# A change to a kernel

A Trainium2 kernel in raw Bass. Each change is traced through the code before it is run; then its result is given, and at the end why.

## The inputs

From the reference program:

~~~python
D_MODEL = 2048
BATCH = 1
SEQ = 256
DEPTH = 1
EPS = 1e-6
ROPE_THETA = 10000.0
Q_BLOCK = 128
MLA_HEADS = 8
MLA_Q_RANK = 768
MLA_KV_RANK = 512
MLA_NOPE = 128
MLA_ROPE = 64
MLA_V = 128
MLA_QK = MLA_NOPE + MLA_ROPE
DIFF_HEADS = 8
DIFF_HD = 64
DIFF_VD = 2 * DIFF_HD
PEER_HEADS = 8
PEER_NKEYS = 128
PEER_EXPERTS = PEER_NKEYS * PEER_NKEYS
PEER_QDIM = 256
PEER_HALF = PEER_QDIM // 2
PEER_TOPK = 16
PEER_CHUNK = 128
OFF_CQ = 0
OFF_CKV = OFF_CQ + MLA_Q_RANK
OFF_KR = OFF_CKV + MLA_KV_RANK
OFF_DQ = OFF_KR + MLA_ROPE
OFF_DK = OFF_DQ + DIFF_HEADS * 2 * DIFF_HD
OFF_DV = OFF_DK + DIFF_HEADS * 2 * DIFF_HD
OFF_GATE = OFF_DV + DIFF_HEADS * DIFF_VD
IN_COLS = OFF_GATE + 2 * D_MODEL
DEPTH_2 = 2
RET_HEADS = 4
RET_HEAD_DIM = D_MODEL // 2 // RET_HEADS
RET_WIDTH = RET_HEADS * RET_HEAD_DIM
CONV_WIDTH = D_MODEL - RET_WIDTH
CONV_K = 3
RET_CHUNK = 128
EVEN_IN = 4 * RET_WIDTH + 4 * CONV_WIDTH
ATTN_HEAD_DIM = 64
ATTN_Q_HEADS = D_MODEL // ATTN_HEAD_DIM
WINDOW = 128
def setup_inputs(seed=0):
    out = dict(first_inputs(seed))
    for name, value in second_inputs(seed + 1).items():
        if name != "x":
            out[name + "_2"] = value
    return out
def setup_inputs(seed=0):
    import zlib
    import numpy as np
    out = dict(_drawn_inputs(seed))
    spreads = {}
    factors = {'b_gate': 4.206,
     'g_cq': 5.305,
     'g_ckv': 3.95,
     'od_norm_w_2': 8.0,
     'od_q_norm_w_2': 8.0,
     'od_k_norm_w_2': 8.0,
     'od_sinks_2': 56.242}
    for name, (base, spread) in spreads.items():
        noise = np.random.default_rng([zlib.crc32(name.encode()), seed]).standard_normal(out[name].shape)
        drawn = base * np.exp(spread * noise) if base else spread * noise
        out[name] = __import__('jax').numpy.asarray(drawn.astype(out[name].dtype))
    for name, factor in factors.items():
        out[name] = (out[name] * factor).astype(out[name].dtype)
    return out
~~~

## The kernel

This version passes the check below. Parts that the changes do not touch are left out, as marked.

~~~python
from contextlib import ExitStack
import concourse.bass as bass
from concourse import mybir
import numpy as np
P = 128
T = 256
D = 2048
F32, F32R, U32 = mybir.dt.float32, mybir.dt.float32r, mybir.dt.uint32
ALU, ACT, AX = mybir.AluOpType, mybir.ActivationFunctionType, mybir.AxisListType
EPS = 1e-6
RAW_SLOTS = 4
SPLIT_SLOTS = 2
BLOCK = 1024
W = 512
# ... lines 15 to 23 left out
AH, AKV, AD = 32, 4, 64
# ... lines 25 to 27 left out
FIRST = {}
_n = 0
for _name, _count in STREAM:
    FIRST[_name] = _n
    _n += _count
N_BLOCKS = _n
GEMMS = {"w_narrow": (1, 8), "w_att": (8, 8), "w_gate": (8, 8), "w_uq": (3, 3), "w_ukv": (4, 2), "w_oa": (4, 4),
         "w_ob": (4, 4), "w_out": (4, 8), "w_qp": (4, 8), "w_ein": (16, 8), "w_eout": (4, 8), "w_oin": (9, 8),
         "w_oout": (4, 8)}
# ... lines 37 to 42 stand in the diff
    FIRST_CHUNK[_name] = _n
    _n += GEMMS[_name][0] if _name in GEMMS else (N_EXPERT_TILES if _name == "w_u" else 0)
class Count:
    def __init__(self):
        self.n = 0
    def next(self, k=1):
        self.n += k
        return self.n
def build(nc, a, out, x2_dram, gates_dram):
    with ExitStack() as ctx:
        def sb(name, cols, dt=F32):
            return ctx.enter_context(nc.sbuf_tensor(name, [P, cols], dt))
        def sem(name):
            return ctx.enter_context(nc.semaphore(name))
        raw = [sb(f"raw{s}", BLOCK) for s in range(RAW_SLOTS)]
# ... lines 58 to 64 left out
        ident = sb("ident", P)
        iota = sb("iota", P)
        iota16 = sb("iota16", 16)
        row_t = sb("row_t", T)
        col_t = sb("col_t", T)
        gate_t = sb("gate_t", T)
        one_row = sb("one_row", 4 * P)
        one_col = sb("one_col", 4 * P)
        w_hi = [sb(f"w_hi{s}", T, F32R) for s in range(2)]
        w_lo = [sb(f"w_lo{s}", T, F32R) for s in range(2)]
        eps = sb("eps", 1)
# ... lines 76 to 84 stand in the diff
            n = 1
            for s in shape:
                n *= s
            o = int(kb * 256)
            v = hall[:, o:o + n]
            if len(shape) == 2:
                v = v.rearrange("p (a b) -> p a b", a=shape[0])
            if len(shape) == 3:
                v = v.rearrange("p (a b c) -> p a b c", a=shape[0], b=shape[1])
            return v
        X = at(0, 2, D)
# ... lines 96 to 98 left out
        DD = at(26.5, 2, 3072)
# ... lines 100 to 103 left out
        O_D = DD[:, :, 0:1024]
        SQ_D = at(94.5, 2, 1024)
        O1 = at(115.5, 2, 1024)
        JUNK = at(115.5, 2048)
# ... lines 108 to 124 left out
        QPT = at(50.5, 16, T)
        KEYS = at(67, 2, NKEYS)
# ... lines 127 to 146 left out
        GALL = at(0, N_EXPERT_TILES, T)
# ... lines 148 to 155 left out
        ST = [at(104 + 1.5 * k, 384) for k in range(2)]
# ... lines 157 to 159 left out
        G_FINAL = at(16, 2048)
        ZT = at(16, 8, T + 2)
        CONVW = at(123, 3, 8)
        P3 = at(16, 2, 4608)
        T3 = at(52, 20, T)
        K3 = at(72, 2, 512)
# ... lines 166 to 177 stand in the diff
        bank = [ctx.enter_context(nc.psum_tensor(f"bank{b}", [P, 512], F32)) for b in range(8)]
        raw_loaded = [sem(f"raw_loaded{s}") for s in range(RAW_SLOTS)]
        hi_ready = sem("hi_ready")
        lo_ready = sem("lo_ready")
        block_used = sem("block_used")
        chunk_out = sem("chunk_out")
        turned = sem("turned")
        turn_hi = sem("turn_hi")
        turn_out = sem("turn_out")
        side = [sem(f"side{k}") for k in range(12)]
        dve_step = sem("dve_step")
        act_step = sem("act_step")
        norm_in = sem("norm_in")
        norm_root = sem("norm_root")
        tm_ready = sem("tm_ready")
        region_free = sem("region_free")
        act_in = sem("act_in")
        act_out = sem("act_out")
        x2_saved = sem("x2_saved")
        out_saved = sem("out_saved")
        att = [{n: sem(f"att{k}_{n}") for n in ("scores", "masked", "exp", "turned", "taken", "pv", "out")}
               for k in range(3)]
        score_mm = sem("score_mm")
        score_out = sem("score_out")
        onehot = sem("onehot")
        gates_staged = sem("gates_staged")
        gates_saved = [sem(f"gates_saved{g}") for g in range(2)]
        stage_free = sem("stage_free")
        gates_back = [sem(f"gates_back{g}") for g in range(2)]
        gates_used = sem("gates_used")
        gated = sem("gated")
        whi_ready = sem("whi_ready")
# ... lines 210 to 215 stand in the diff
        conv_ready = sem("conv_ready")
        conv_hi = sem("conv_hi")
        pair_mm = sem("pair_mm")
        block = ctx.enter_context(nc.Block())
        @block.sync
        def _(sp):
            def load(name, b, i, per):
                g = FIRST[name] + b
                width = a[name].shape[2]
                if i is None:
                    if g >= RAW_SLOTS:
                        sp.wait_ge(lo_ready, g - RAW_SLOTS + 1)
                    src = a[name][b]
                else:
# ... lines 230 to 236 stand in the diff
                if n > head:
                    with sp.Fori(0, (n - head) // RAW_SLOTS) as i:
                        for s in range(RAW_SLOTS):
                            load(name, head + s, i, RAW_SLOTS)
        @block.gpsimd
        def _(gp):
            def load(dst, src, k):
                gp.dma_start(dst, src).then_inc(side[k], 16)
            def row(name, dst, k, lo_=0, n=None):
                v = a[name]
                n = v.shape[1] if n is None else n
                gp.dma_start(dst, v[:, lo_:lo_ + n].to_broadcast([P, n])).then_inc(side[k], 16)
# ... lines 249 to 285 left out
            gp.wait_ge(block_used, FIRST["w_v"] + 2 * (N_EXPERT_TILES - 4))
# ... lines 287 to 298 left out
            load(COS3, a["cos64"], 9)
            load(SIN3, a["sin64"], 9)
            load(BAND, a["band"], 9)
            gp.wait_ge(region_free, freed.next())
            gp.dma_start(out.rearrange("(t p) d -> p t d", p=P), X3).then_inc(out_saved, 16)
            gp.wait_ge(out_saved, 16)
        SIDE_N = {10: 16, 11: 16, 0: 32, 1: 96, 2: 48, 3: 32, 4: 32, 5: 32, 6: 64, 7: 16, 8: 16, 9: 96}
        def mla_unit(h):
# ... lines 307 to 331 stand in the diff
        def cols(v, k):
            return [v[:, t, k * 128:k * 128 + 128] for t in range(2)]
        TURNS = {
            "h1": [cols(X, k) for k in range(16)],
            "lat": [cols(CQV, k) for k in range(6)] + [[CQV[:, t, 832 + k * 128:960 + k * 128] for t in range(2)]
                                                       for k in range(4)],
# ... lines 338 to 356 left out
        def pairs(name):
            v = TURNS[name]
            return [v[k:k + 2] for k in range(0, len(v), 2)]
        @block.tensor
        def _(pe):
            turns = Count()
            ready = Count()
            def turn_pair(pair):
                n = turns.next()
                if n > 2:
                    pe.wait_ge(turn_out, n - 2)
                dst = bank[4 + n % 2]
                for k, tile in enumerate(pair):
                    for t in range(2):
                        mm = pe.transpose(dst[:, k * T + t * P:k * T + t * P + P], tile[t], ident[:, :])
                mm.then_inc(turned, 1)
            def turn(name, first=0):
                for pair in pairs(name)[first:]:
                    turn_pair(pair)
            def gemm_chunk(name, c, i, body, k0=0, width=W, beside=None, slot=0):
# ... lines 377 to 382 left out
                for q in range(nb):
# ... lines 384 to 389 left out
                    for kk in range(2):
# ... lines 391 to 393 left out
                        for t in range(2):
# ... lines 395 to 398 left out
                            mm = pe.matmul(acc, xl, h_[:, s], start=False, stop=last)
# ... lines 400 to 402 left out
            def gemm(name, k0=0, head=0, tail=0, beside=None):
                n, nb = GEMMS[name]
                loops = (n - head - tail) // 2 if n >= 8 else 0
                for c in range(head):
                    gemm_chunk(name, c, None, 0, k0)
                if loops:
                    with pe.Fori(0, loops) as i:
                        for c in range(2):
                            gemm_chunk(name, head + c, i, 2, k0)
                for c in range(head + 2 * loops, n):
                    slot = (c - (n - tail)) * nb
                    gemm_chunk(name, c, None, 0, k0, W, beside if slot >= 0 else None, slot)
            def attention_steps(k):
                A, s = ATT[k], att[k]
                U = A["units"]
                def scores(u):
                    nb = len(A["score_banks"])
                    if u >= nb:
                        pe.wait_ge(s["masked"], u - nb + 1)
                    dst = bank[A["score_banks"][u % nb]]
                    qk = U[u]["qk"]
                    for o, q0, k0, n in ((0, 0, 0, 128), (128, 128, 0, 256)):
                        for j, (q, kk) in enumerate(qk):
                            mm = pe.matmul(dst[:, o:o + n], q[:, q0:q0 + 128], kk[:, k0:k0 + n], start=j == 0,
                                           stop=j == len(qk) - 1)
                    mm.then_inc(s["scores"], 1)
                def turn_probs(u):
                    pe.wait_ge(s["exp"], u + 1)
                    nb = len(A["turn_banks"])
                    if u >= nb:
                        pe.wait_ge(s["taken"], u - nb + 1)
                    dst = bank[A["turn_banks"][u % nb]]
                    S = A["S"][u % 3]
                    for j, o in enumerate((0, 129, 257)):
                        mm = pe.transpose(dst[:, j * P:j * P + P], S[:, o:o + 128], ident[:, :])
                    mm.then_inc(s["turned"], 1)
                def values(u):
# ... lines 440 to 446 stand in the diff
                return scores, turn_probs, values
            def attention(k):
                scores, turn_probs, values = attention_steps(k)
                n = len(ATT[k]["units"])
                for step in range(n + 3):
                    if step < n:
                        scores(step)
                    if 2 <= step < n + 2:
                        turn_probs(step - 2)
                    if step >= 3:
                        values(step - 3)
            pe.wait_ge(side[0], SIDE_N[0])
            pe.wait_ge(tm_ready, ready.next())
            turn("h1")
            pe.wait_ge(turn_out, turns.n)
            gemm_chunk("w_narrow", 0, None, 0, width=320)
            gemm("w_att", head=2)
            scores, turn_probs, values = attention_steps(1)
            def beside_gate(slot):
                if slot == 16:
                    pe.wait_ge(tm_ready, ready.next())
                if 16 <= slot < 24:
                    turn_pair(pairs("diff")[slot - 16])
                if slot == 25:
                    pe.wait_ge(turn_out, turns.n)
# ... lines 472 to 591 left out
            def ret_scores(h):
# ... lines 593 to 596 left out
                for o, k0, q0, n in ((0, 0, 0, 256), (256, 128, 128, 128)):
                    for j in range(2):
                        mm = pe.matmul(bank[4 + h % 2][:, o:o + n], T2[:, 8 + 2 * h + j, k0:k0 + 128],
                                       T2[:, 2 * h + j, q0:q0 + n], start=j == 0, stop=j == 1)
                mm.then_inc(ret_mm, 1)
            def ret_values(h):
# ... lines 603 to 605 left out
                s, dst = ST[h % 2], bank[6 + h % 2]
# ... lines 607 to 609 left out
                pe.matmul(dst[:, 256:512], s[:, 256:384], v[1], start=False, stop=True).then_inc(ret_o, 1)
            def beside_ein(slot):
                if slot in (13, 40, 70):
                    pe.wait_ge(tm_ready, ready.next())
# ... lines 614 to 621 left out
                if 40 <= slot < 44:
                    turn_pair(pairs("conv_z")[slot - 40])
                if 70 <= slot < 74:
                    turn_pair(pairs("conv_g")[slot - 70])
            gemm("w_ein", tail=10, beside=beside_ein)
            pe.wait_ge(tm_ready, ready.next())
            turn("even")
            pe.wait_ge(tm_ready, ready.next())
            gemm("w_eout")
# ... lines 631 to 645 stand in the diff
            gemm("w_oout")
        @block.scalar
        def _(act):
            steps = Count()
            turns = Count()
            norms = Count()
            norms.next()
            gives = Count()
            def done(ins):
                ins.then_inc(act_step, 1)
                act.wait_ge(act_step, steps.next())
            def split(b, i=None, per=0, width=BLOCK):
# ... lines 658 to 660 left out
                if i is None:
                    act.wait_ge(raw_loaded[s], 16 * (b // RAW_SLOTS + 1))
                    if b >= SPLIT_SLOTS:
                        act.wait_ge(block_used, b - SPLIT_SLOTS + 1)
                else:
                    act.wait_ge(raw_loaded[s], i * (16 * per // RAW_SLOTS) + 16 * (b // RAW_SLOTS + 1))
                    act.wait_ge(block_used, i * per + (b - SPLIT_SLOTS + 1))
                act.activation(hi[d][:, 0:width], raw[s][:, 0:width], ACT.Copy).then_inc(hi_ready, 1)
            def gemm(name, tail=0, beside=None):
                n, nb = GEMMS[name]
                width = 640 if name == "w_narrow" else BLOCK
                loops = (n - tail) // 2 if n >= 8 else 0
                b0 = FIRST[name] + 1
                if loops:
                    with act.Fori(0, loops) as i:
                        for q in range(2 * nb):
                            split(b0 + q, i, 2 * nb)
                for q in range(2 * loops * nb, n * nb):
                    split(b0 + q, width=width if q < n * nb - 1 else BLOCK)
                    if beside is not None and q >= (n - tail) * nb:
                        beside(q - (n - tail) * nb)
            def turn_split(name, k0=0):
                for j, pair in enumerate(pairs(name)):
                    n = turns.next()
                    act.wait_ge(turned, n)
                    dst = xt_hi_t[:, (k0 + 2 * j) * T:(k0 + 2 * j + len(pair)) * T]
                    act.activation(dst, bank[4 + n % 2][:, 0:len(pair) * T], ACT.Copy).then_inc(turn_hi, 1)
            def norm(src, n):
                for t in range(2):
                    act.wait_ge(norm_in, norms.next())
                    done(act.activation(at_junk[:, 0:n], src[:, t], ACT.Square, accum_out=ss[:, t:t + 1]))
                    done(act.activation(root[:, t:t + 1], ss[:, t:t + 1], ACT.Sqrt, bias=eps[:, 0:1], scale=1.0 / n))
                    act.sem_inc(norm_root, 1)
            def group_root(src, dst, n):
                act.wait_ge(norm_in, norms.next())
                act.activation(dst, src, ACT.Sqrt, bias=eps[:, 0:1], scale=1.0 / n).then_inc(norm_root, 1)
            def attention_steps(k):
                A, s = ATT[k], att[k]
                U = A["units"]
                def exp(u):
                    act.wait_ge(s["masked"], u + 1)
# ... lines 702 to 708 stand in the diff
                    act.wait_ge(s["turned"], u + 1)
                    if u >= 2:
                        act.wait_ge(s["pv"], u - 1)
                    src = bank[A["turn_banks"][u % len(A["turn_banks"])]]
                    act.activation(A["PT"][u % 2], src[:, 0:384], ACT.Copy).then_inc(s["taken"], 1)
                return exp, take
            def attention(k):
                exp, take = attention_steps(k)
                n = len(ATT[k]["units"])
                for step in range(n + 2):
                    if step < n:
                        exp(step)
                    if step >= 2:
                        take(step - 2)
            at_junk = JUNK
            act.wait_ge(norm_in, 1)
# ... lines 725 to 729 left out
            exp, take = attention_steps(1)
            def beside_gate(slot):
                if slot == 14:
                    act.wait_ge(act_in, gives.next())
# ... lines 734 to 840 left out
            def silu(v, n):
                act.wait_ge(chunk_out, n + 1)
                act.activation(v, v, ACT.Silu).then_inc(act_out, 1)
# ... lines 844 to 850 left out
            for pair in pairs("ret") + pairs("conv_z") + pairs("conv_g"):
                turns.next()
            gemm("w_ein", tail=10, beside=beside_ein)
            silu(P2[:, :, 3584:4096], FIRST_CHUNK["w_ein"] + 15)
            act.wait_ge(conv_ready, 8)
            act.activation(xt_hi_t[:, 8 * T:16 * T], T2[:, 8:16].rearrange("p a b -> p (a b)"), ACT.Copy)\
               .then_inc(conv_hi, 1)
            turn_split("even")
            gemm("w_eout")
# ... lines 860 to 882 stand in the diff
        def _(dve):
            steps = Count()
            turns = Count()
            roots = Count()
            gives = Count()
            def done(ins):
                ins.then_inc(dve_step, 1)
                dve.wait_ge(dve_step, steps.next())
            def split(b, i=None, per=0, width=BLOCK):
# ... lines 892 to 898 left out
                dve.tensor_tensor(lo[d][:, 0:width], raw[s][:, 0:width], hi[d][:, 0:width].bitcast(F32), ALU.subtract)\
                   .then_inc(lo_ready, 1)
            def gemm(name, take, head=0, tail=0, beside=None):
                n, nb = GEMMS[name]
                width = 640 if name == "w_narrow" else BLOCK
                loops = (n - head - tail) // 2 if n >= 8 else 0
                def chunk(c, i):
                    b = FIRST[name] + 1 + c * nb
                    g = FIRST_CHUNK[name] + c
                    for q in range(nb):
                        split(b + q, i, 2 * nb, width if q < nb - 1 else BLOCK)
                        if c >= n - tail and i is None:
                            beside((c - (n - tail)) * nb + q)
                    if i is None:
                        dve.wait_ge(block_used, b + nb - 1)
                    else:
                        dve.wait_ge(block_used, i * (2 * nb) + (b + nb - 1))
                    for t in range(2):
                        ins = take(c, i, t, bank[2 * (g % 2) + t])
                    ins.then_inc(chunk_out, 1)
                for c in range(head):
                    chunk(c, None)
                if loops:
                    with dve.Fori(0, loops) as i:
                        for c in range(2):
                            chunk(head + c, i)
                for c in range(head + 2 * loops, n):
                    chunk(c, None)
            def span(c, i, o=0):
                return slice(o + c * W, o + c * W + W) if i is None else bass.ds(i * (2 * W) + (o + c * W), W)
            def copy_to(dst):
                return lambda c, i, t, acc: dve.tensor_copy(dst[:, t, span(c, i)], acc[:, :])
# ... lines 931 to 937 left out
            def turn_take(name, dst, j):
                k = len(pairs(name)[j])
                n = turns.next()
                dve.wait_ge(turned, n)
                dve.tensor_copy(dst[:, 2 * j:2 * j + k].rearrange("p a b -> p (a b)"), bank[4 + n % 2][:, 0:k * T])\
                   .then_inc(turn_out, 1)
            def turn_plain(name, dst, first=0):
                for j in range(first, len(pairs(name))):
                    turn_take(name, dst, j)
            n_hi = Count()
            def ready():
                dve.sem_inc(tm_ready, 1)
            def norm(src, dst, gain, ask=True, ask_next=False):
                if ask:
                    dve.sem_inc(norm_in, 2)
                for t in range(2):
# ... lines 954 to 957 left out
                    if ask_next:
                        dve.sem_inc(norm_in, 1)
            def rope(src, dst, n, d, cos, sin, scratch):
                h = d // 2
                rot = scratch[:, 0:n * d].rearrange("p (n d) -> p n d", n=n)
# ... lines 963 to 970 left out
            def heads(v, n):
                return v.rearrange("p (n d) -> p n d", n=n)
            def attention_steps(k):
                A, s = ATT[k], att[k]
                U = A["units"]
                def mask(u):
                    S, sink = A["S"][u % 3], U[u]["sink"]
                    dve.wait_ge(s["scores"], u + 1)
                    if u >= 3:
                        dve.wait_ge(s["turned"], u - 2)
# ... lines 981 to 1004 stand in the diff
                        else:
                            ins = dve.tensor_scalar(o[t], acc, rsum[:, j + t:j + t + 1], None, ALU.mult)
                    ins.then_inc(s["out"], 1)
                return mask, take
            def attention(k):
                mask, take = attention_steps(k)
                n = len(ATT[k]["units"])
                for step in range(n + 3):
                    if step < n:
                        mask(step)
                    if step >= 3:
                        take(step - 3)
                dve.wait_ge(att[k]["out"], n)
            done(dve.memset(eps[:, :], EPS))
            dve.sem_inc(norm_in, 1)
            for t in range(2):
                dve.wait_ge(side[10 + t], SIDE_N[10 + t])
                dve.sem_inc(norm_in, 1)
            split(0, width=640)
            dve.wait_ge(side[0], SIDE_N[0])
            norm(X, X, G1, ask=False)
            ready()
            dve.sem_inc(region_free, 1)
# ... lines 1028 to 1035 left out
            mul = lambda v, w: dve.tensor_tensor(v, v, w, ALU.mult)
            mask, take = attention_steps(1)
            def beside_gate(slot):
# ... lines 1039 to 1041 left out
                if slot < 12:
                    t, part = divmod(slot, 6)
# ... lines 1044 to 1307 left out
            def beside_ein(slot):
# ... lines 1309 to 1396 left out
                if slot == 77:
                    dve.wait_ge(act_out, gives.next())
# ... lines 1399 to 1404 left out
            dve.wait_ge(act_out, gives.next())
# ... lines 1406 to 1411 left out
            dve.wait_ge(turn_out, turns.n)
            ready()
            add_x3 = lambda c, i, t, acc: dve.tensor_tensor(X3[:, t, span(c, i)], acc[:, :], X3[:, t, span(c, i)],
                                                            ALU.add)
            dve.sem_inc(region_free, 1)
            gemm("w_eout", add_x3)
            dve.wait_ge(chunk_out, FIRST_CHUNK["w_oin"])
            dve.sem_inc(norm_in, 2)
            dve.wait_ge(side[8], SIDE_N[8])
# ... lines 1421 to 1484 stand in the diff
            dve.wait_ge(chunk_out, FIRST_CHUNK["w_oout"] + 4)
            dve.sem_inc(region_free, 1)
def _blocks(w, width=W):
    k, n = w.shape
    v = w.reshape(k // 256, 2, P, n // width, width).transpose(3, 0, 2, 1, 4)
    return np.ascontiguousarray(v).reshape(-1, P, 2 * width)
def _chunks(blocks, order):
    return np.ascontiguousarray(blocks.reshape(len(order), -1, P, BLOCK)[order]).reshape(-1, P, BLOCK)
def _rope_tables(d, full):
    inv = (np.float32(10000.0) ** (-np.arange(0, d, 2, dtype=np.float32) / np.float32(d))).astype(np.float32)
    ang = (np.arange(T, dtype=np.float32)[:, None] * inv[None, :]).astype(np.float32)
    cos, sin = np.cos(ang).astype(np.float32), np.sin(ang).astype(np.float32)
    if full:
        cos, sin = np.concatenate([cos, cos], 1), np.concatenate([-sin, sin], 1)
# ... lines 1499 to 1551 left out
~~~

## The check

Each version is built for the chip and then run in the instruction-level simulator with its race detector on. The run must end, and the outputs must be finite and agree with the reference within bounds. A version can fail by a data race, a semaphore race, a deadlock, NaN or inf, wrong values, a read of memory that it has not written, or a refusal by the build. The simulator fills memory that was never written with NaN and refuses most reads of bytes that still belong to an earlier tile. The race detector takes semaphore waits and drains, with what follows from them, as order. Queue order serves between TensorE's matmuls and transposes, except in the row-tile case below; on another engine it does not order a compute instruction's write after an earlier compute instruction's read, whatever the distance. It also counts as data races, when nothing orders them, two engines on one PSUM bank and 32-partition quadrant, reads included; two matmuls from different row tiles of one tiling mode into one bank and quadrant; and two Pool instructions in which different Q7 cores both read or both write the same 16 partitions, the cores being counted from each operand's start partition. A wait on an engine's compute instruction covers its earlier compute instructions. Most reads of SBUF or PSUM bytes last written under another tensor's name are refused, padding included.

## Change 1, to the kernel above

~~~diff
--- before.py
+++ after.py
@@ -37,6 +37,7 @@
 N_EXPERT_TILES = 128
 EVEN_ORDER = [0, 1, 2, 3, 4, 5, 10, 11, 12, 13, 8, 9, 14, 15, 6, 7]
 ROUTE_TILES, GATE_TILES = 48, 64
+OIN_ORDER = [4, 0, 1, 2, 3, 5, 6, 7, 8]
 FIRST_CHUNK = {}
 _n = 0
 for _name, _ in STREAM:
@@ -76,9 +77,9 @@
         ss = sb("ss", 2)
         root = sb("root", 16)
         rstd = sb("rstd", 16)
-        nmax = sb("nmax", 8)
-        sums = sb("sums", 8)
-        rsum = sb("rsum", 8)
+        nmax = sb("nmax", 16)
+        sums = sb("sums", 16)
+        rsum = sb("rsum", 16)
         lam = sb("lam", 4)
         ss2 = sb("ss2", 16)
         def at(kb, *shape):
@@ -166,12 +167,15 @@
         QN, KN, SINKS = at(76, 64), at(76.25, 64), at(76.5, 32)
         COS3, SIN3 = at(76.75, 2, 64), at(77.25, 2, 64)
         BAND = at(78, 384)
-        SQ3 = at(80, 2, 2304)
-        S_3 = [at(80 + 1.625 * k, 386) for k in range(3)]
-        PT_3 = [at(85 + 1.5 * k, 384) for k in range(2)]
+        SQ3, ROT3 = at(80, 2, 512), at(84, 2, 512)
+        S_3 = [at(114 + 1.625 * k, 386) for k in range(3)]
+        PT_3 = [at(119 + 1.5 * k, 384) for k in range(2)]
+        COSQ, SINQ = at(122, 2, 64), at(122.5, 2, 64)
+        COSK, SINK = at(123, 2, 64), at(123.5, 2, 64)
         SS3 = sb("ss3", 72)
         RT3 = sb("rt3", 72)
         RS3 = sb("rs3", 72)
+        ss3, rt3, rs3 = [v[:, :].rearrange("p (t n) -> p t n", t=2) for v in (SS3, RT3, RS3)]
         O3 = at(98, 2, D)
         H3 = at(98, 2, D)
         GAIN3 = at(114, D)
@@ -210,6 +214,8 @@
         wlo_ready = sem("wlo_ready")
         ret_mm = sem("ret_mm")
         sq_ready = sem("sq_ready")
+        qk_turned = sem("qk_turned")
+        qk_taken = sem("qk_taken")
         ret_s = sem("ret_s")
         ret_o = sem("ret_o")
         ret_out = sem("ret_out")
@@ -230,7 +236,17 @@
                     sp.wait_ge(lo_ready, i * per + (g - RAW_SLOTS + 1))
                     src = a[name][i * per + b]
                 sp.dma_start(raw[g % RAW_SLOTS][:, 0:width], src).then_inc(raw_loaded[g % RAW_SLOTS], 16)
+            def load_oin(b):
+                g = FIRST["w_oin"] + b
+                nb = GEMMS["w_oin"][1]
+                sp.wait_ge(lo_ready, g - RAW_SLOTS + 1)
+                sp.dma_start(raw[g % RAW_SLOTS][:, :], a["w_oin"][OIN_ORDER[b // nb] * nb + b % nb])\
+                  .then_inc(raw_loaded[g % RAW_SLOTS], 16)
             for name, n in STREAM:
+                if name == "w_oin":
+                    for b in range(n):
+                        load_oin(b)
+                    continue
                 head = n if n < 16 else n % RAW_SLOTS
                 for b in range(head):
                     load(name, b, None, 0)
@@ -307,25 +323,31 @@
             r = slice(64 * (h % 2), 64 * (h % 2) + 64)
             return dict(qk=[(TT[:, h], TT[:, 12 + h]), (TT[r, 8 + h // 2], TT[r, 20])],
                         v=[KV[:, t, h * 256 + 128:h * 256 + 256] for t in range(2)],
-                        o=[O1[:, t, h * 128:h * 128 + 128] for t in range(2)], add=False, vd=128, sink=None)
+                        o=[O1[:, t, h * 128:h * 128 + 128] for t in range(2)], add=False, vd=128, sink=None,
+                        norm=None)
         def diff_unit(u):
             h, w = u // 2, u % 2
             r = slice(64 * w, 64 * w + 64)
             return dict(qk=[(TT_D[r, h], TT_D[r, 8 + h])],
                         v=[DD[:, t, 2048 + h * 128:2048 + h * 128 + 128] for t in range(2)],
-                        o=[O_D[:, t, h * 128:h * 128 + 128] for t in range(2)], add=w == 1, vd=128, sink=None)
+                        o=[O_D[:, t, h * 128:h * 128 + 128] for t in range(2)], add=w == 1, vd=128, sink=None,
+                        norm=None)
         def swa_unit(h):
             r = slice(64 * (h % 2), 64 * (h % 2) + 64)
             g = h // (AH // AKV)
             return dict(qk=[(T3[r, h // 2], T3[r, 16 + g])],
                         v=[P3[:, t, 2304 + g * 64:2304 + g * 64 + 64] for t in range(2)],
-                        o=[O3[:, t, h * 64:h * 64 + 64] for t in range(2)], add=False, vd=64, sink=h)
+                        o=[O3[:, t, h * 64:h * 64 + 64] for t in range(2)], add=False, vd=64, sink=h,
+                        norm=[RS3[:, 36 * t + h:36 * t + h + 1] for t in range(2)])
         ATT = [dict(units=[mla_unit(h) for h in range(H)], scale=MLA_SCALE, mask=CAUSAL, S=S_1, PT=PT_1,
-                    score_banks=(0, 1), turn_banks=(2, 3)),
+                    score_banks=(0, 1), turn_banks=(2, 3), value_banks=(6, 7), value_step=0),
                dict(units=[diff_unit(u) for u in range(2 * H)], scale=DIFF_SCALE, mask=CAUSAL, S=S_D, PT=PT_D,
-                    score_banks=(4,), turn_banks=(5,)),
-               dict(units=[swa_unit(h) for h in range(AH)], scale=float(AD) ** -0.5, mask=BAND, S=S_3, PT=PT_3,
-                    score_banks=(0, 1), turn_banks=(2, 3))]
+                    score_banks=(4,), turn_banks=(5,), value_banks=(6, 7), value_step=0),
+               dict(units=[swa_unit(h) for h in range(AH)], scale=None, mask=BAND, S=S_3, PT=PT_3,
+                    score_banks=(4,), turn_banks=(5,), value_banks=(6, 6), value_step=128)]
+        def values_at(A, u):
+            o = A["value_step"] * (u % 2)
+            return bank[A["value_banks"][u % 2]][:, o:o + 2 * A["units"][u]["vd"]]
         def seg(S, qb, sink):
             o, n = (0, 128) if qb == 0 else (129, 256)
             return S[:, o:o + n + (1 if sink else 0)]
@@ -440,7 +462,7 @@
                     pe.wait_ge(s["taken"], u + 1)
                     if u >= 2:
                         pe.wait_ge(s["out"], u - 1)
-                    pt, dst, vd, v = A["PT"][u % 2], bank[6 + u % 2], U[u]["vd"], U[u]["v"]
+                    pt, dst, vd, v = A["PT"][u % 2], values_at(A, u), U[u]["vd"], U[u]["v"]
                     pe.matmul(dst[:, 0:vd], pt[:, 0:128], v[0], start=True, stop=True)
                     pe.matmul(dst[:, vd:2 * vd], pt[:, 128:256], v[0], start=True, stop=False)
                     pe.matmul(dst[:, vd:2 * vd], pt[:, 256:384], v[1], start=False, stop=True).then_inc(s["pv"], 1)
@@ -631,15 +653,36 @@
             pe.wait_ge(tm_ready, ready.next())
             turn("h4")
             pe.wait_ge(turn_out, turns.n)
+            scores, turn_probs, values = attention_steps(2)
+            qk_turns = Count()
+            def turn_qk(pair):
+                n = qk_turns.next()
+                if n > 1:
+                    pe.wait_ge(qk_taken, n - 1)
+                for k, tile in enumerate(pair):
+                    for t in range(2):
+                        mm = pe.transpose(bank[7][:, k * T + t * P:k * T + t * P + P], tile[t], ident[:, :])
+                mm.then_inc(qk_turned, 1)
             def beside_oin(slot):
-                if slot == 26:
-                    pe.wait_ge(tm_ready, ready.next())
-                if slot >= 26:
-                    turn_pair(pairs("swa")[slot - 26])
-            gemm("w_oin", tail=4, beside=beside_oin)
-            turn("swa", first=6)
-            pe.wait_ge(turn_out, turns.n)
-            attention(2)
+                if slot in (14, 15):
+                    if slot == 14:
+                        pe.wait_ge(tm_ready, ready.next())
+                    turn_qk(pairs("swa")[8 + slot - 14])
+                g, part = divmod(slot - 16, 8)
+                if 0 <= g < AKV and part in (4, 5):
+                    if part == 4:
+                        pe.wait_ge(tm_ready, ready.next())
+                    turn_qk(pairs("swa")[2 * g + part - 4])
+                u = slot - 23
+                if 0 <= u < AH:
+                    if u % 8 == 0:
+                        pe.wait_ge(qk_taken, 2 + 2 * (u // 8 + 1))
+                    scores(u)
+                if 0 <= u - 3 < AH:
+                    turn_probs(u - 3)
+                if 0 <= u - 5 < AH:
+                    values(u - 5)
+            gemm("w_oin", tail=9, beside=beside_oin)
             pe.wait_ge(tm_ready, ready.next())
             turn("o3")
             pe.wait_ge(turn_out, turns.n)
@@ -702,7 +745,7 @@
                     S = A["S"][u % 3]
                     for qb in range(2):
                         v = seg(S, qb, U[u]["sink"] is not None)
-                        j = 2 * (u % 4) + qb
+                        j = 2 * (u % 8) + qb
                         ins = act.activation(v, v, ACT.Exp, bias=nmax[:, j:j + 1], accum_out=sums[:, j:j + 1])
                     ins.then_inc(s["exp"], 1)
                 def take(u):
@@ -860,23 +903,30 @@
             at_junk = at(52, D)
             norm(X3, D)
             turn_split("h4")
+            exp, take = attention_steps(2)
             def beside_oin(slot):
-                if slot < 4:
-                    if slot == 0:
-                        act.wait_ge(chunk_out, FIRST_CHUNK["w_oin"] + 5)
-                    t, half = divmod(slot, 2)
-                    c = slice(1152 * half, 1152 * half + 1152)
-                    act.activation(SQ3[:, t, c], P3[:, t, c], ACT.Square).then_inc(sq_ready, 1)
-                if slot == 5:
-                    group_root(SS3[:, 0:72], RT3[:, 0:72], AD)
-                if slot in (9, 17, 25):
-                    c = 2560 + 512 * (slot // 8 - 1)
-                    silu(P3[:, :, c:c + 512], FIRST_CHUNK["w_oin"] + 5 + slot // 8 - 1)
-            gemm("w_oin", tail=4, beside=beside_oin)
+                if 0 <= slot - 27 < AH:
+                    take(slot - 27)
+                if 0 <= slot - 25 < AH:
+                    exp(slot - 25)
+                if slot == 8:
+                    act.wait_ge(chunk_out, FIRST_CHUNK["w_oin"] + 1)
+                    for t in range(2):
+                        act.activation(SQ3[:, t, 0:256], P3[:, t, 2048:2304], ACT.Square).then_inc(sq_ready, 1)
+                if slot == 10:
+                    group_root(ss3[:, :, 32:36], rt3[:, :, 32:36], AD)
+                g, part = divmod(slot - 16, 8)
+                if 0 <= g < AKV and part == 0:
+                    act.wait_ge(chunk_out, FIRST_CHUNK["w_oin"] + g + 2)
+                    for t in range(2):
+                        act.activation(SQ3[:, t], P3[:, t, 512 * g:512 * g + 512], ACT.Square).then_inc(sq_ready, 1)
+                if 0 <= g < AKV and part == 2:
+                    group_root(ss3[:, :, 8 * g:8 * g + 8], rt3[:, :, 8 * g:8 * g + 8], AD)
+                if slot in (61, 62, 66):
+                    c = {61: 5, 62: 6, 66: 7}[slot]
+                    silu(P3[:, :, 512 * c:512 * c + 512], FIRST_CHUNK["w_oin"] + c)
+            gemm("w_oin", tail=9, beside=beside_oin)
             silu(P3[:, :, 4096:4608], FIRST_CHUNK["w_oin"] + 8)
-            for pair in pairs("swa"):
-                turns.next()
-            attention(2)
             turn_split("o3")
             gemm("w_oout")
         @block.vector
@@ -981,24 +1031,25 @@
                     acc = bank[A["score_banks"][u % len(A["score_banks"])]]
                     if sink is not None:
                         dve.tensor_copy(S[:, 128:386:257], SINKS[:, sink:sink + 1].to_broadcast([P, 2]))
-                    dve.scalar_tensor_tensor(out=S[:, 0:128], in0=acc[:, 0:128], scalar=A["scale"],
+                    scale = U[u]["norm"] or [A["scale"]] * 2
+                    dve.scalar_tensor_tensor(out=S[:, 0:128], in0=acc[:, 0:128], scalar=scale[0],
                                              in1=A["mask"][:, 0:128], op0=ALU.mult, op1=ALU.add)
-                    done(dve.scalar_tensor_tensor(out=S[:, 129:385], in0=acc[:, 128:384], scalar=A["scale"],
+                    done(dve.scalar_tensor_tensor(out=S[:, 129:385], in0=acc[:, 128:384], scalar=scale[1],
                                                   in1=A["mask"][:, 128:384], op0=ALU.mult, op1=ALU.add))
                     for qb in range(2):
-                        j = 2 * (u % 4) + qb
+                        j = 2 * (u % 8) + qb
                         ins = dve.tensor_reduce(nmax[:, j:j + 1], seg(S, qb, sink is not None), AX.X, ALU.max,
                                                 negate=True)
                     ins.then_inc(s["masked"], 1)
                 def take(u):
                     dve.wait_ge(s["pv"], u + 1)
-                    j = 2 * (u % 4)
+                    j = 2 * (u % 8)
                     vd, o = U[u]["vd"], U[u]["o"]
                     done(dve.reciprocal(rsum[:, j:j + 2], sums[:, j:j + 2]))
                     if U[u]["add"]:
                         done(dve.tensor_scalar(rsum[:, j:j + 2], rsum[:, j:j + 2], lam[:, 0:1], None, ALU.mult))
                     for t in range(2):
-                        acc = bank[6 + u % 2][:, t * vd:(t + 1) * vd]
+                        acc = values_at(A, u)[:, t * vd:(t + 1) * vd]
                         if U[u]["add"]:
                             ins = dve.scalar_tensor_tensor(out=o[t], in0=acc, scalar=rsum[:, j + t:j + t + 1], in1=o[t],
                                                            op0=ALU.mult, op1=ALU.add)
@@ -1421,64 +1472,96 @@
             norm(X3, H3, GAIN3, ask=False)
             ready()
             turn_split("h4")
-            QK3 = [P3[:, t, 0:2304].rearrange("p (n d) -> p n d", n=36) for t in range(2)]
+            mask, take = attention_steps(2)
+            qk_turns = Count()
+            norm3 = float(AD) ** -0.5
+            def take_qk(j):
+                n = qk_turns.next()
+                dve.wait_ge(qk_turned, n)
+                dve.tensor_copy(T3[:, 2 * j:2 * j + 2].rearrange("p a b -> p (a b)"), bank[7][:, :]).then_inc(qk_taken, 1)
+            def turned_half(v, rot, sin, n):
+                dve.tensor_tensor(rot[:, :, 0:32], v[:, :, 32:64], sin[:, 0:32].unsqueeze(1).to_broadcast([P, n, 32]),
+                                  ALU.mult)
+                return dve.tensor_tensor(rot[:, :, 32:64], v[:, :, 0:32],
+                                         sin[:, 32:64].unsqueeze(1).to_broadcast([P, n, 32]), ALU.mult)
             def beside_oin(slot):
-                if 2 <= slot < 6:
-                    t, half = divmod(slot - 2, 2)
-                    h = slice(18 * half, 18 * half + 18)
-                    dve.wait_ge(sq_ready, slot - 1)
-                    ins = dve.tensor_reduce(SS3[:, 36 * t + 18 * half:36 * t + 18 * half + 18],
-                                            SQ3[:, t].rearrange("p (n d) -> p n d", n=36)[:, h], AX.X, ALU.add)
+                if 0 <= slot - 24 < AH:
+                    mask(slot - 24)
+                if 0 <= slot - 29 < AH:
+                    take(slot - 29)
+                if slot == 3:
+                    dve.wait_ge(side[9], SIDE_N[9])
+                    for gain, cos, sin in ((QN, COSQ, SINQ), (KN, COSK, SINK)):
+                        g2 = gain.unsqueeze(1)
+                        dve.tensor_tensor(cos, COS3, g2.to_broadcast([P, 2, 64]), ALU.mult)
+                        dve.tensor_tensor(sin[:, :, 0:32], SIN3[:, :, 0:32], g2[:, :, 32:64].to_broadcast([P, 2, 32]),
+                                          ALU.mult)
+                        ins = dve.tensor_tensor(sin[:, :, 32:64], SIN3[:, :, 32:64],
+                                                g2[:, :, 0:32].to_broadcast([P, 2, 32]), ALU.mult)
                     done(ins)
-                    if slot == 5:
+                if slot == 9:
+                    dve.wait_ge(sq_ready, 2)
+                    for t in range(2):
+                        ins = dve.tensor_reduce(ss3[:, t, 32:36], heads(SQ3[:, t, 0:256], 4), AX.X, ALU.add)
+                    done(ins)
+                    dve.sem_inc(norm_in, 1)
+                if slot == 11:
+                    dve.wait_ge(norm_root, roots.next())
+                    done(dve.reciprocal(rs3[:, :, 32:36], rt3[:, :, 32:36]))
+                    for t in range(2):
+                        k = heads(P3[:, t, 2048:2304], 4)
+                        ins = mul(k, rs3[:, t, 32:36].unsqueeze(2).to_broadcast([P, 4, 64]))
+                    done(ins)
+                if slot in (12, 13):
+                    t = slot - 12
+                    k = heads(P3[:, t, 2048:2304], 4)
+                    rot = heads(ROT3[:, t, 0:256], 4)
+                    k3 = K3[:, t].rearrange("p (g w d) -> p g w d", g=4, w=2)
+                    done(turned_half(k, rot, SINK[:, t], 4))
+                    done(mul(k, COSK[:, t].unsqueeze(1).to_broadcast([P, 4, 64])))
+                    for w in range(2):
+                        ins = dve.tensor_tensor(k3[:, :, w], k, rot, ALU.add)
+                    done(ins)
+                    if slot == 13:
+                        ready()
+                if slot in (16, 17):
+                    take_qk(8 + slot - 16)
+                g, part = divmod(slot - 16, 8)
+                if 0 <= g < AKV:
+                    q = [heads(P3[:, t, 512 * g:512 * g + 512], 8) for t in range(2)]
+                    rot = [heads(ROT3[:, t], 8) for t in range(2)]
+                    rs = rs3[:, :, 8 * g:8 * g + 8]
+                    if part == 0:
+                        dve.wait_ge(chunk_out, FIRST_CHUNK["w_oin"] + g + 2)
+                        done(turned_half(q[0], rot[0], SINQ[:, 0], 8))
+                    if part == 1:
+                        dve.wait_ge(sq_ready, 2 * (g + 2))
+                        for t in range(2):
+                            ins = dve.tensor_reduce(ss3[:, t, 8 * g:8 * g + 8], heads(SQ3[:, t], 8), AX.X, ALU.add)
+                        done(ins)
                         dve.sem_inc(norm_in, 1)
-                if slot == 7:
-                    dve.wait_ge(side[9], SIDE_N[9])
-                    dve.wait_ge(norm_root, roots.next())
-                    done(dve.reciprocal(RS3[:, :], RT3[:, :]))
-                if 7 <= slot < 11:
-                    t, half = divmod(slot - 7, 2)
-                    h = slice(18 * half, 18 * half + 18)
-                    r = RS3[:, 36 * t + 18 * half:36 * t + 18 * half + 18]
-                    done(mul(QK3[t][:, h], r.unsqueeze(2).to_broadcast([P, 18, 64])))
-                if 11 <= slot < 15:
-                    t, half = divmod(slot - 11, 2)
-                    if half == 0:
-                        ins = mul(QK3[t][:, 0:18], QN.unsqueeze(1).to_broadcast([P, 18, 64]))
-                    else:
-                        mul(QK3[t][:, 18:32], QN.unsqueeze(1).to_broadcast([P, 14, 64]))
-                        ins = mul(QK3[t][:, 32:36], KN.unsqueeze(1).to_broadcast([P, 4, 64]))
-                    done(ins)
-                if 15 <= slot < 25:
-                    t, part = divmod(slot - 15, 5)
-                    k3 = K3[:, t].rearrange("p (g w d) -> p g w d", g=4, w=2)
-                    sq = SQ3[:, t].rearrange("p (n d) -> p n d", n=36)
-                    qk = QK3[t]
-                    cos, sin = COS3[:, t], SIN3[:, t]
-                    if part == 0:
-                        dve.tensor_tensor(sq[:, :, 0:32], qk[:, :, 32:64],
-                                          sin[:, 0:32].unsqueeze(1).to_broadcast([P, 36, 32]), ALU.mult)
-                    if part == 1:
-                        done(dve.tensor_tensor(sq[:, :, 32:64], qk[:, :, 0:32],
-                                               sin[:, 32:64].unsqueeze(1).to_broadcast([P, 36, 32]), ALU.mult))
+                        done(turned_half(q[1], rot[1], SINQ[:, 1], 8))
                     if part in (2, 3):
-                        h = slice(18 * (part - 2), 18 * (part - 2) + 18)
-                        done(mul(qk[:, h], cos.unsqueeze(1).to_broadcast([P, 18, 64])))
-                    if part == 4:
-                        dve.tensor_tensor(qk[:, 0:32], qk[:, 0:32], sq[:, 0:32], ALU.add)
-                        for w in range(2):
-                            ins = dve.tensor_tensor(k3[:, :, w], qk[:, 32:36], sq[:, 32:36], ALU.add)
-                        done(ins)
-                if slot == 25:
-                    ready()
-                if slot >= 27:
-                    turn_take("swa", T3, slot - 27)
-            gemm("w_oin", copy_to(P3), tail=4, beside=beside_oin)
-            turn_plain("swa", T3, first=5)
-            attention(2)
-            gives.next(4)
-            dve.wait_ge(act_out, gives.n)
-            done(dve.tensor_tensor(O3, O3, P3[:, :, 2560:4608], ALU.mult))
+                        t = part - 2
+                        done(mul(q[t], COSQ[:, t].unsqueeze(1).to_broadcast([P, 8, 64])))
+                        done(dve.tensor_tensor(q[t], q[t], rot[t], ALU.add))
+                    if part == 3:
+                        ready()
+                        dve.wait_ge(norm_root, roots.next())
+                        done(dve.reciprocal(rs, rt3[:, :, 8 * g:8 * g + 8]))
+                        done(dve.tensor_scalar(rs, rs, norm3, None, ALU.mult))
+                    if part in (5, 6):
+                        take_qk(2 * g + part - 5)
+                if slot in (63, 64, 68):
+                    c = {63: 0, 64: 1, 68: 2}[slot]
+                    dve.wait_ge(act_out, gives.next())
+                    done(mul(O3[:, :, 512 * c:512 * c + 512], P3[:, :, 2560 + 512 * c:3072 + 512 * c]))
+            def take_oin(c, i, t, acc):
+                o = OIN_ORDER[c] * W
+                return dve.tensor_copy(P3[:, t, o:o + W], acc[:, :])
+            gemm("w_oin", take_oin, tail=9, beside=beside_oin)
+            dve.wait_ge(act_out, gives.next())
+            done(mul(O3[:, :, 1536:2048], P3[:, :, 4096:4608]))
             ready()
             turn_split("o3")
             gemm("w_oout", add_x3)
~~~

### Trace

1. Hunks in order.
 - `OIN_ORDER` puts chunk 4 (K and V columns) first. `nmax`, `sums`, `rsum` go from 8 to 16 columns.
 - `SQ3` shrinks, `ROT3` is new, and `S_3`/`PT_3` move to 114..122 KB. `COSQ`, `SINQ`, `COSK`, `SINK` sit at 122..124, with 3-D views `ss3`, `rt3`, `rs3`.
 - New semaphores `qk_turned`, `qk_taken`.
 - SP loads `w_oin` unrolled through `load_oin`.
 - Units gain `norm`. `ATT[2]` uses score bank 4, turn bank 5, and values in bank 6 for both parities with `value_step=128`; `values_at` picks the columns.
 - PE, ACT and DVE run attention 2 beside `w_oin` with `tail=9`, slots 0..71. Q/K transposes go through bank 7.
 - `mask` takes a per-row scale, and indices become `2 * (u % 8)`.
 - Q normalisation moves into the score scale, and gains fold into the rope tables. `take_oin` reorders columns, and the O3 multiply is split in four.

2. Space. `P3` 16..52, `T3` 52..72, `K3` 72..76, tables to 79.5, `SQ3` 80..84, `ROT3` 84..88, `O3` 98..114. `S_3` ends at 117.25+1.508=118.758, `PT_3` covers 119..122, tables end at 124. `GALL = at(0, 128, T)` already reaches 128 KB, so all fit. `GAIN3` (114..122) is read by DVE's norm, long before `mask(0)` writes `S_3` at slot 24, with many `done` waits between. The three small tensors add 96 bytes.

3. Stream. Block b comes from `OIN_ORDER[b // nb] * nb + b % nb`: b=0 reads 32, b=8 reads 0, b=71 reads 71. `take_oin` writes chunk 0 to columns 2048..2559 and chunk 1 to 0..511, which matches. The wait `lo_ready >= g - 3` equals the old one.

4. Slot model. DVE slot s follows the split of block s+1, which needs block s-1 used; PE slot s follows block s. The PE beside call itself is in omitted lines; it is taken as following the block's matmuls. A PE slot may then wait on a DVE slot up to s+1.

5. K path. ACT slot 8 waits for chunk 0, copied after DVE slot 7, and raises `sq_ready` to 2. DVE 9 reduces, ACT 10 takes the root, DVE 11 the reciprocal, and DVE 12 and 13 rotate and call `ready()`. PE 14 transposes into bank 7. PE 15 waits `qk_taken >= 1`, given at DVE 16, which needs block 15 only. DVE 17 takes the second pair. No cycle.

6. Tables. `side[9]` reaches 96, awaited at slot 3. `sin[:, :, 0:32]` carries gain 32..63, the gain of its source half. K is scaled before rotation. Q is rotated unscaled, then `RS3` with `norm3` scales each query row per t, the same product algebraically. The scalar is a [P,1] fp32 SBUF operand with one PSUM tensor input, which is legal.

7. Q groups. For g=0: ACT 16 squares (`sq_ready` 4), DVE 17 waits 4, ACT 18 takes the root, DVE 19 calls `ready()` and later finishes `rs`. PE 20 and 21 transpose, with `qk_taken` needed at 2 and 3. DVE 21 and 22 take, giving 4. PE 23 waits 4 for `scores(0)`. For g=3 the same places are 40..46, before `scores(24)` at 47, which needs 10. `rs` is ready at DVE 19+8g, before `mask(8g)` at 24+8g. `SQ3` is rewritten at ACT 24 after `chunk_out` for chunk 2, which follows DVE's reduce. These close.

8. Could the attention pipeline deadlock? PE slot s does `scores(s-23)`, `turn_probs(s-26)`, `values(s-28)`; ACT does `take(s-27)`, then `exp(s-25)`; DVE does `mask(s-24)`, then `take(s-29)`. At s=29, PE `scores(6)` needs `masked` 6 from DVE 29, whose mask(5) needs `scores(5)` from PE 28. `turn_probs(3)` needs exp(3) from ACT 28 and taken 3 from ACT 29, and that take(2) needs turned 3 from PE 28. `values(1)` needs taken 2 from ACT 28. Nothing waits in a ring. Last trip: `values(31)` at 59, `take(31)` at 60.

9. PSUM sharing. Bank 4 has one buffer: `scores(u)` waits `masked >= u`, which the last DVE instruction of `mask(u-1)` gives after its reads. Bank 5: `turn_probs(u)` waits `taken >= u`. Bank 7: each transpose pair waits `qk_taken >= n-1`. All three alternate strictly.

10. Bank 6. Before, `bank[6 + u % 2]` put successive units in different banks. Now `value_banks=(6, 6)` gives even u columns 0..127 and odd u 128..255 of one bank, over all partitions. The guard in `values` is unchanged: `if u >= 2: pe.wait_ge(s["out"], u - 1)`, which only covers `take(u-2)`. Does anything else order `take(u-1)` against `values(u)`?
 For u=1, PE slot 29 runs `values(1)`, writing bank 6 columns 128..255. DVE slot 29 runs `take(0)`, reading columns 0..127 after `pv >= 1`.
 - `values(1)` has no `out` wait. The PE's latest knowledge of DVE is `masked >= 6`, from `mask(5)`, which stands before `take(0)` in DVE's slot 29.
 - exp(3) and taken 2 and 3 come from ACT work depending on masks and transposes, not on `out`.
 - Block 29's split was issued before DVE slot 28, so it does not cover `take(0)` either.
 - In reverse, `take(0)` waits only `pv >= 1`, and the split of block 30 before it needs block 28, not PE slot 29.
 So the accesses are unordered. The middle trip u=16 repeats it: `values(16)` at PE 44 waits `out >= 15`, while `take(15)` at DVE 44 needs `out` 16 and is not awaited. u=31 is the same, waiting for 30 outputs.

11. Do the disjoint columns excuse it? No: the Trainium skill's PSUM page says a TensorE write and a VectorE read on one bank and quadrant collide even at disjoint columns, and that guarding must be by bank and quadrant. The `first_mm` clearing itself does no harm, since each unit's matmuls are issued together and finished regions are only read.

12. Remaining places. Silu at ACT 61, 62 and 66 follows copies of chunks 5, 6 and 7 (the last after DVE 63). The four `act_out` gives are consumed at 63, 64, 68 and the end. Heads 0..7, 8..15 and 16..23 of `O3` finish at DVE 36, 44 and 52, before their multiplies. The 16-column statistics cover eight units, while exp-to-take distance is about four.

13. Weighing. Values and waits appear sound elsewhere, and no deadlock precedes slot 29. The one fault is the shared value bank with a wait that lets `values(u)` overlap `take(u-1)`. No path orders the pair, so the race detector should report it whatever the timing. The forecast is a data race in the form of a PSUM bank conflict on bank 6.

Verdict before the run: it fails with a data race (chance of passing: 5 in 100).

### Result

The version failed with a data race.

~~~text
PsumBankConflict: PSUM bank conflict (core 0): PE WRITE(bank6) and the earlier DVE READ(bank6) both use PSUM bank 6, partitions 0-31, and nothing orders them: the earlier instruction is DVE instruction #2620 and engine PE is only synchronized with DVE instructions through #2617.
Prior Instruction I-16785 : DVE TensorScalarPtr out=[dt.float32@hall_set+27200:[[32768, 128], [1, 64]]] in=[dt.float32@bank6_set+192:[[512, 128], [1, 64]], dt.float32@rsum_set+3:[[16, 128], [1, 1]]] op0=AluOpType.mult reverse0=False op1=AluOpType.bypass reverse1=False apply_transpose=False is_tensor_scalar_addr=False is_scalar_tensor_tensor=False is_tensor_tensor_scan=False negate_second_output=False  update:S[att2_out]++1
Current Instruction I-9828 :  PE Matmult wait:S[att2_out]>=1 out=[dt.float32@bank6_set:[[512, 128], [1, 64]]] in=[dt.float32@hall_set+6400:[[32768, 128], [1, 64]], dt.float32@hall_set+30464:[[32768, 128], [1, 128]]] start_tensor_calc=True stop_tensor_calc=True tile_size=(128, 128) tile_position=(0, 0) 
~~~

## Trying a fix

Step 10 found this. The message is its u=2 instance: `values(2)`, waiting only for `att2_out` >= 1, writes bank 6 against `take(1)`'s read at +192 with `rsum` +3. PE knows DVE through #2617, not #2620. The wait must count distinct value banks; none is spare.

~~~diff
--- before.py
+++ after.py
@@ -461,6 +461,7 @@
                 def values(u):
                     pe.wait_ge(s["taken"], u + 1)
-                    if u >= 2:
-                        pe.wait_ge(s["out"], u - 1)
+                    nb = len(set(A["value_banks"]))
+                    if u >= nb:
+                        pe.wait_ge(s["out"], u - nb + 1)
                     pt, dst, vd, v = A["PT"][u % 2], values_at(A, u), U[u]["vd"], U[u]["v"]
                     pe.matmul(dst[:, 0:vd], pt[:, 0:128], v[0], start=True, stop=True)
~~~

With one distinct bank, `values(u)` waits for u outputs, so `take(u-1)` has finished reading; the other attentions keep their old wait. The new risk is a deadlock. At slot 29, `values(1)` needs `take(0)` in DVE slot 29, which needs `pv` 1 and `scores(5)`, both from PE slot 28, and block 30's split, which needs block 28. No ring closes. A fault behind the first remains possible, chiefly numerical, but none was found. Chance of passing: 86 in 100.

The patched version passed the check.

The pass bears out that an out-count of u in `values(u)` removes the conflict. The patch cures the fault on a chip's terms too, though it was not run on one. It gives up the overlap of `values(u)` with `take(u-1)` in attention 2. `values(2)` also waits for `taken` >= 3, which does not order DVE's `take(1)`.

## Why change 1 failed

The deciding rule is in the stated check and the Trainium skill's PSUM page: two engines must not touch one bank and quadrant together, even at disjoint columns. Before the change, units alternated between banks 6 and 7, where waiting two units back suffices; attentions 0 and 1 keep that. The page reports `PSUM_COLLISION` and wrong read data where such accesses overlap in time; that overlap was not run on a chip.

The trace in hindsight. The forecast before the run was right. Step 10 decided it by setting the unchanged `out` wait against the shared bank, and step 11 supplied the disjoint-column rule. The `u=1` example is false: PE slot 29 is also part 5 of group 1, so `turn_qk` waits `qk_taken>=5` before `values(1)`, and DVE gives that in its slot 29 by `take_qk(2)`, after `take(0)`. That orders the `u=1` pair, so `values(2)` is the first one exposed. The same kind of `turn_qk` wait covers u=9 at slot 37 and u=17 at slot 45, so step 13's "No path orders the pair" is too wide. Step 10 is therefore false in saying that `masked >= 6` is the PE's latest knowledge of DVE there and that `values(1)` and `take(0)` are unordered. Its `u=16` and `u=31` cases have no such cover: they wait for 15 and 30 outputs, each one short, and its conclusion holds. Step 4's slot model rested on left-out lines of `gemm_chunk`. The patched version passed, so the check found no further fault behind this one.

To carry over. When double buffers in two PSUM banks are folded into halves of one bank, recount the writer's wait: it, or another path of order, must cover the previous unit's reader on the other engine, because disjoint columns of one bank and quadrant still conflict.
